# A change to a kernel

A Trainium2 kernel in raw Bass. Each change is traced through the code before it is run; then its result is given, and at the end why.

## The inputs

From the reference program:

~~~python
D_MODEL = 2048
BATCH = 1
SEQ = 256
DEPTH = 2
DEC_BATCH = 8
DEC_SEQ = 1
PAST_LEN = 2048
PAGE_SIZE = 128
N_A_LAYERS = DEPTH // 2
N_B_LAYERS = DEPTH - N_A_LAYERS
RMS_EPS = 1e-6
D_POOL = D_MODEL
POOL_WINDOWS = (2, 4, 8, 16)
N_POOL_GROUPS = len(POOL_WINDOWS)
POOL_GROUP_DIM = D_POOL // N_POOL_GROUPS
POOL_STATE = max(POOL_WINDOWS) - 1
HEAD_DIM = 128
DIL_PATTERNS = ((128, 1), (512, 4), (2048, 16))
N_DIL_GROUPS = len(DIL_PATTERNS)
HEADS_PER_GROUP = D_MODEL // 256
N_KV_HEADS = HEADS_PER_GROUP // 2
KV_DIM = N_KV_HEADS * HEAD_DIM
DIL_BLOCK = 128
MAX_WINDOW = max(w for w, _ in DIL_PATTERNS)
N_MEM = 256
MEM_HEADS = 4
MEM_HEAD_DIM = 128
MEM_DIM = MEM_HEADS * MEM_HEAD_DIM
D_FF = -(-8 * D_MODEL // (3 * 256)) * 256
kernel_name = 'yoco_pool_dilated_mem_decoder_step'
~~~

The reference program's inputs, by name, type and shape:

~~~text
x_prompt: float32 [1, 256, 2048]
x_sample: float32 [8, 1, 2048]
mem_prompt: float32 [1, 256, 2048]
state_pool: float32 [1, 8, 15, 2048]
cache_win_k: float32 [8, 2048, 4, 128]
cache_win_v: float32 [8, 2048, 4, 128]
cache_mem_k: float32 [2, 8, 256, 4, 128]
cache_mem_v: float32 [2, 8, 256, 4, 128]
norm_mix: float32 [2, 2048]
norm_mem_q: float32 [2, 2048]
norm_mem_kv: float32 [2, 2048]
norm_ffn: float32 [2, 2048]
pool_w_in: float32 [1, 2048, 2048]
pool_w_group: float32 [1, 4, 512, 512]
pool_scale: float32 [1, 2048]
pool_w_out: float32 [1, 2048, 2048]
norm_kv: float32 [2048]
w_k_shared: float32 [2048, 512]
w_v_shared: float32 [2048, 512]
dil_w_q: float32 [1, 2048, 3072]
dil_w_o: float32 [1, 1024, 2048]
mem_w_q: float32 [2, 2048, 512]
mem_w_k: float32 [2, 2048, 512]
mem_w_v: float32 [2, 2048, 512]
mem_w_o: float32 [2, 512, 2048]
ffn_w_gate: float32 [2, 2048, 5632]
ffn_w_up: float32 [2, 2048, 5632]
ffn_w_down: float32 [2, 5632, 2048]
norm_final: float32 [2048]
~~~

## The kernel

This version passes the check below. Parts that the changes do not touch are left out, as marked.

~~~python
from contextlib import ExitStack
import numpy as np
import concourse.bass as bass
from concourse import mybir
F32 = mybir.dt.float32
F32R = mybir.dt.float32r
ALU = mybir.AluOpType
ACT = mybir.ActivationFunctionType
AX = mybir.AxisListType
P = 128
D = 2048
DC = D // P
TP = 256
TS = 8
T = TP + TS
FF = 5632
FC = FF // P
MEMD = 512
NH_MEM = 4
KVH = 4
NG = 3
NH = 8
# ... lines 23 to 29 left out
BLK = 2048
NSPLIT = 4
PARTS = (16, 16, 12)
GAIN = {"memkv": (0, 16), "mix": (32, 48), "memq": (64, 80), "ffn": (96, 112), "kv": (128,), "final": (144,),
        "scale": (160,)}
PHASES = [
# ... lines 36 to 38 left out
    ("mq0", 4, 2), ("mo0", 4, 8),
# ... lines 40 to 42 left out
    ("mq1", 4, 2), ("mo1", 4, 8),
# ... lines 44 to 46 left out
N0, G0 = {}, {}
_n = _g = 0
for _name, _nb, _ni in PHASES:
    N0[_name], G0[_name] = _n, _g
# ... lines 51 to 61 left out
CACHED_SLOT = dict(CACHED)
CACHED_LAND, _c = {}, [0] * 15
for _k, _s in CACHED:
    _c[_s] += 32 if _k == ("state", 0) else 16
    CACHED_LAND[_k] = _c[_s]
H0 = {"p": 0, "z": 8, "m0": 16, "f0": 21, "dil": 43, "m1": 55, "f1": 60}
GEN = {"memkv0": 0, "mix0": 1, "memq0": 2, "ffn0": 3, "kv": 4, "mix1": 5, "memq1": 6, "ffn1": 7}
E0 = {"m0": 0, "dil": NH_MEM + 2, "m1": NH_MEM + 2 + NH + KVH}
SC0 = {"m0": 0, "dil": TS, "m1": TS + 4 * KVH}
VU0 = {"m0": 0, "dil": TS, "m1": TS + 4 * KVH}
STORED = [64, 64, 128, 128, 192, 192]
GAINS_IN = 16 * 7
XHI = {"memkv0": 0, "mix0": 1}
XS0 = {"memq0": 0, "ffn0": 16, "kv": 32, "mix1": 48, "memq1": 64, "ffn1": 80}
# ... lines 76 to 78 left out
def trunk(nc, a, o):
    (y_p, y_s, pool_p, pool_s, wk_p, wv_p, k_s, v_s, mem_k_p, mem_v_p) = o
    ctx = ExitStack()
    with ctx:
# ... lines 83 to 86 left out
        with nc.sbuf_tensor("whi", [P, NSPLIT, BLK], F32R) as whi:
            pass
        whi_flat = sb("whi_flat", [P, NSPLIT, BLK])
        with nc.sbuf_tensor("wlo", [P, NSPLIT, BLK], F32R) as wlo:
            pass
        raw = sb("raw", [P, NSPLIT, BLK])
        kx = sb("kx", [P, 2 * BLK])
# ... lines 94 to 103 left out
        mKT = sb("mKT", [P, 2, NH_MEM, TP])
        mV = sb("mV", [P, 2, 2, MEMD])
        kv_flat = sb("kv_flat", [P, KVH * T + 2 * MEMD])
        KT = kv_flat[:, 0:KVH * T].rearrange("p (h t) -> p h t", h=KVH)
        V = kv_flat[:, KVH * T:KVH * T + 2 * MEMD].rearrange("p (c k) -> p c k", c=2)
# ... lines 109 to 121 left out
        qm = att[:, 0:4 * T].rearrange("p (h t) -> p h t", h=NH_MEM)
        NJ = P + 1
        def sample_keys():
            return kx[:, 0:TS * NG * NJ].rearrange("p (g b j) -> p g b j", g=NG, b=TS)
        def sample_values_at(kv, g, b):
            if kv == KVH - 1:
                home, at = xs_flat, 1152 + g * 1024
            elif g == 0:
                home, at = (kx, TS * NG * NJ) if b < TS - 1 else (tmp, 2064 - (TS - 1) * P)
            else:
                home, at = ((mKT[:, 0].rearrange("p h t -> p (h t)"), mV[:, 0].rearrange("p c k -> p (c k)"))[g - 1], 0)
            return home, at + b * P
        memory_rows_in, memory_rows_turned = kx[:, 0:BLK], kx[:, BLK:2 * BLK]
        m_turned = nc.dram_tensor("m_turned", (2 * 4 * BLK, P), F32, kind="Internal").ap()
        rows_in, rows_turned = kx[:, 0:NG * MEMD], kx[:, NG * MEMD:2 * NG * MEMD]
        k_turned = nc.dram_tensor("k_turned", (NG * MEMD, TS * P), F32, kind="Internal").ap()
        def KTm(b):
            home, at = ((kx, 0), (att, 4 * T), (kx, BLK), (hA_flat, 8 * T))[b // 2]
            return home[:, at + (b % 2) * 1024:at + (b % 2 + 1) * 1024].rearrange("p (h j) -> p h j", h=NH_MEM)
        QzD = att[:, 3168:3552].rearrange("p (k g b c) -> p k g b c", k=KVH, g=NG, b=TS)
        QzM = att[:, 3936:4064].rearrange("p (b h c) -> p b h c", b=TS, h=NH_MEM)
# ... lines 143 to 158 left out
        VT = att[:, 2048:2048 + 4 * T].rearrange("p (h t) -> p h t", h=KVH)
        S = tmp[:, 0:1152]
        def scores_of(h):
            return (xs_flat[:, 0:768], xs_flat[:, 768:1152]) if h == NH - 1 else (S[:, 0:768], S[:, 768:1152])
# ... lines 163 to 170 left out
        PTzM = tmp[:, 1808:2064].rearrange("p (k b h c) -> p k b h c", k=2, b=TS, h=NH_MEM)
# ... lines 172 to 175 left out
        Vsm = sq[0:TS, :, :].rearrange("p m t -> p (m t)")[:, 0:MEMD]
        sq_flat = sq[:, :, :].rearrange("p m t -> p (m t)")
        Vrep = sq_flat[:, 0:MEMD]
# ... lines 179 to 185 left out
        half_used = sem("half_used")
# ... lines 187 to 191 left out
        h_ready = sem("h_ready")
# ... lines 193 to 196 left out
        sq_ready, sq_added = sem("sq_ready"), sem("sq_added")
# ... lines 198 to 201 left out
        nb_ready, e_ready, p_ready = sem("nb_ready"), sem("e_ready"), sem("p_ready")
# ... lines 203 to 205 left out
        memory_keys_in = [sem(f"memory_keys_in{i}") for i in range(4)]
# ... lines 207 to 209 left out
        rows_landed, keys_blocked, keys_stored = sem("rows_landed"), sem("keys_blocked"), sem("keys_stored")
# ... lines 211 to 219 left out
        heads_turned, heads_copied, heads_out, heads_high = (sem("heads_turned"), sem("heads_copied"), sem("heads_out"),
                                                             sem("heads_high"))
        inverse_ready, scales_ready = sem("inverse_ready"), sem("scales_ready")
# ... lines 223 to 230 stand in the diff
            return following
        def kcols(w, k0, nk, c0, nco):
# ... lines 233 to 237 left out
        def weight_source(n):
# ... lines 239 to 250 left out
            if name[:2] == "mq":
                return pair_block(a["mem_w_q"][int(name[2])], i // 2, i % 2)
            if name[:2] == "mo":
# ... lines 254 to 258 left out
            if name == "dq":
                hp, g = divmod(i // 2, NG)
                return kcols(a["dil_w_q"][0], 8 * (i % 2), 8, (g * NH + 2 * hp) * P, 256)
# ... lines 262 to 275 left out
        def cached(key, j=0):
            s = CACHED_SLOT[key]
            if key[0] == "mem":
                return hA_flat[:, key[1] * BLK:(key[1] + 1) * BLK]
            if key == ("x", 0):
                return tmp[:, 0:BLK]
            if key == ("x", 1):
                return kv_flat[:, 0:BLK]
# ... lines 284 to 287 left out
            if key[0][0] == "m":
                home, at = {5: (hA_flat, 8 * T), 9: (kv_flat, 0), 10: (kx, BLK)}.get(s, (xs_flat, s * BLK))
                return home[:, at:at + BLK]
# ... lines 291 to 312 left out
        def landed(eng, n, half, more=0):
            eng.wait_ge(raw_in[n % NSPLIT][half], more * 4 + 16 * (n // NSPLIT + 1))
        def half_block(buf, n, half):
            return buf[:, n % NSPLIT, half * BLK // 2:(half + 1) * BLK // 2]
        def by_columns(n):
            name = [p for p, nb, _ in PHASES if nb and N0[p] <= n][-1]
            return name in ("grp", "mo0", "mo1", "f0d2", "f1d2", "doa", "dob")
        xg = xs_flat[:, 0:DC * T].rearrange("p (m t) -> p m t", m=DC)
        def output_item(k):
# ... lines 322 to 325 left out
            at = 2 * j if c == 1 else 2 * (g % 2)
            src = banks[0:rows, at:at + 2, :].rearrange("p b c -> p (b c)")
            return rows, dst[:, 1024 * j:1024 * (j + 1)], src, Rc[0:rows, c:c + 1]
# ... lines 329 to 335 stand in the diff
                        for i in (1, 3):
                            load_cached(eng, (f"mv{l}", i))
                src = weight_source(n)
                nk = src.shape[1]
                for half in range(2):
                    if n >= NSPLIT:
                        eng.wait_ge(half_used, 2 * (n - NSPLIT) + (2 if by_columns(n - NSPLIT) else 1 + half))
                    ks = slice(half * nk // 2, (half + 1) * nk // 2)
                    eng.dma_start(raw_as(n % NSPLIT, nk)[:, ks, :], src[:, ks, :]).then_inc(raw_in[n % NSPLIT][half], 16)
            def loop_blocks(name, turns, per, source):
# ... lines 346 to 348 left out
                with eng.Fori(peeled, turns) as i:
                    for j in range(per):
                        n = N0[name] + j
                        src = source(i, j)
                        for half in range(2):
                            eng.wait_ge(half_used, 2 * per * i + 2 * (n - NSPLIT) + 1 + half)
# ... lines 355 to 398 left out
        def _(eng):
            at = [0]
            following = counter()
# ... lines 402 to 407 left out
            def upto(n):
                while at[0] <= min(n, NBLOCKS - 1):
                    hi(at[0])
                    at[0] += 1
# ... lines 412 to 421 left out
            def softmax_exp(parts):
                following(eng, nb_ready)
# ... lines 424 to 436 left out
            def squares(gen, j, g):
                q = SQ0[gen]
                eng.wait_ge(acc_free, g + 1)
                if j > 1 or j and q:
                    eng.wait_ge(sq_added, 8 * q + j - 1)
                nc.scalar.activation((sq if j else ssq)[:, :, :], x[:, 2 * j:2 * j + 2, :], ACT.Square).then_inc(sq_ready, 1)
            def high_tiles(gen, m0, g=None):
                if g is not None:
                    eng.wait_ge(acc_free, g + 1)
                for m in (m0, m0 + 1):
                    c = gain_column(gen, m)
                    nc.scalar.activation(xs[:, m, 0, :], x[:, m, :], ACT.Copy, scale=gains[:, c:c + 1]).then_inc(xs_high, 1)
                if g is not None:
                    squares(gen, m0 // 2, g)
            def high_items(gen, l):
                upto(N0[f"mo{l}"] + 3)
                for i in range(4):
                    for j in range(2):
                        high_tiles(gen, 4 * i + 2 * j, G0[f"mo{l}"] + 2 * i + j)
                    if i:
                        upto(N0[f"mo{l}"] + min(i + 3, 5))
            def memory_queries(l):
                upto(N0[f"mq{l}"] + 2)
                root(STAT[f"memq{l}"])
                upto(N0[f"mq{l}"] + 3)
            def mem_attention(l):
                mo = N0[f"mo{l}"]
                sc = 2 * (G0[f"mq{l}"] % 2)
# ... lines 465 to 473 left out
                def head_high(h):
                    eng.wait_ge(heads_out, 4 * l + h + 1)
                    src = acc[:, 2 * ((G0[f"mq{l}"] + 1) % 2) + 1, 0:TP] if h % 2 else ab[:, 3, 0:TP]
                    nc.scalar.activation(hA[:, h, 0, 0:TP], src, ACT.Copy).then_inc(heads_high, 1)
                upto(mo)
# ... lines 479 to 485 stand in the diff
                head_exp(3)
                head_high(1)
# ... lines 488 to 495 stand in the diff
                for part in range(3):
                    n, g, turns = N0[f"f{l}g{part}"], G0[f"f{l}g{part}"], PARTS[part] // 2
# ... lines 498 to 512 left out
                    if part < 2:
# ... lines 514 to 517 left out
                        at[0] = nd + 18
                    else:
                        at[0] = n + 4 * turns + 2
            def rows_sum(c, piece, pieces):
# ... lines 522 to 524 left out
                w, col = BLK // pieces, (0, 1, 4)[c + piece]
# ... lines 526 to 547 left out
            at[0] = 1
# ... lines 549 to 584 left out
            eng.wait_ge(half_used, 2 * (N0["memk0"] + 4))
# ... lines 586 to 592 left out
            for gi in range(4):
                upto(N0["grp"] + gi + 2)
                for j in range(2):
                    g = G0["grp"] + 2 * gi + j
                    eng.wait_ge(half_used, 2 * (N0["grp"] + gi) + 1 + j)
# ... lines 598 to 617 left out
            for m in range(0, DC, 2):
                if m % 8 == 0:
                    eng.wait_ge(half_used, 2 * (N0["vsh"] + 3 + m // 8))
# ... lines 621 to 625 left out
            def dil_exp(h):
                c = 2 * (h == NH - 1)
# ... lines 628 to 638 left out
            def last_scales(h):
                eng.wait_ge(inverse_ready, h - 5)
                for i in range(2):
                    d = 12 + 2 * (h == NH - 1) + i
                    last = nc.scalar.activation(scales[:, i, :], ident[:, :], ACT.Copy, scale=small[:, d:d + 1])
                last.then_inc(scales_ready, 1)
            def last_probabilities(h):
                eng.wait_ge(last_turned, h - 5)
                nc.scalar.copy(PT[:, :], ab[:, 1 if h == NH - 1 else 3, 0:384]).then_inc(last_copied, 1)
            def last_head(h):
                eng.wait_ge(last_out, h - 5)
                nc.scalar.activation(hA[:, h, 0, 0:TP], ab[:, 1 if h == NH - 1 else 3, 0:TP], ACT.Copy).then_inc(last_high, 1)
# ... lines 651 to 681 left out
                    eng.wait_ge(rms_ready, 1)
                rows, dst, src, r = output_item(k)
                nc.scalar.activation(dst, src, ACT.Copy, scale=r).then_inc(y_out[1], 1)
# ... lines 685 to 691 stand in the diff
                if g >= 2:
                    eng.wait_ge(acc_free, more + (g - 1))
            def products(out, s, col, tile, first, last):
# ... lines 695 to 701 left out
            def htile(k, width=T):
                h, k = (hA, k) if k < 8 else (hB, k - 8)
                return h[:, k, 0, 0:width], h[:, k, 1, 0:width]
            def xs_wait(gen):
# ... lines 706 to 711 stand in the diff
                    for k in range(8):
                        if k % 4 == 0:
                            block_ready(n + i, k // 4, nmore)
# ... lines 715 to 719 left out
                        if k % 4 == 3:
                            last.then_inc(half_used, 1)
# ... lines 722 to 734 left out
            def quad_item(n, g, nb, tile, ready, after_first=None):
                for i in range(nb):
                    block_ready(n + i, 1)
                    for m in range(4):
                        if i == 0 and m % 2 == 0:
                            item_free(g + m // 2)
                        for k in range(4):
                            if m == 0 and ready is not None:
                                ready(4 * i + k)
                            last = products(acc[:, 2 * ((g + m // 2) % 2) + m % 2, 0:T], (n + i) % NSPLIT,
                                            k * 512 + m * P, tile(4 * i + k), i == k == 0, i == nb - 1 and k == 3)
                        if m % 2 == 1:
                            last.then_inc(half_used, 1)
            def value_phase(name, tile, ready, after=None, after_block=0):
                n, g = N0[name], G0[name]
                item_free(g)
                for i in range(4):
# ... lines 752 to 762 left out
                    for k in range(4):
# ... lines 764 to 769 left out
                        if k % 2 == 1:
                            last.then_inc(half_used, 1)
# ... lines 772 to 793 left out
            def statistics(gen):
                q = SQ0[gen]
                eng.wait_ge(sq_added, 8 * (q + 1))
# ... lines 797 to 804 left out
            def mem_attention(l):
                n, g = N0[f"mq{l}"], G0[f"mq{l}"]
                h0 = H0[f"m{l}"]
                sc, vo = 2 * (g % 2), 2 * ((g + 1) % 2)
                def scores(h):
                    eng.wait_ge(acc_free, g + h // 2 + 1)
                    if h >= 2:
                        eng.wait_ge(e_ready, E0[f"m{l}"] + h - 1)
                    for q in range(2):
                        last = mm(ab[:, h % 2, q * TP:(q + 1) * TP], qm[:, h, q * P:(q + 1) * P], mKT[:, l, h, :],
# ... lines 815 to 821 stand in the diff
                                                       Pm[:, h % 2, q, k * P:(k + 1) * P], ident[:, :])
                    last.then_inc(heads_turned, 1)
                def weigh(h):
                    eng.wait_ge(heads_copied, 4 * l + h + 1)
                    if h >= 2:
                        eng.wait_ge(h_ready, h0 + h - 1)
                    out = acc[:, vo + 1, 0:TP] if h % 2 else ab[:, 3, 0:TP]
                    for k in range(2):
                        last = mm(out, mV[:, l, k, h * P:(h + 1) * P], PTm[:, k, :], start=k == 0, stop=k == 1)
                    last.then_inc(heads_out, 1)
                def sample_scores(q):
                    eng.wait_ge(qz_ready, l + 1)
                    for i in (2 * q, 2 * q + 1):
                        eng.wait_ge(memory_keys_in[i], 64 * (l + 1))
                    for h in range(NH_MEM):
                        for b in range(4 * q, 4 * q + 4):
                            r = 32 * (b % 4)
                            last = mm(acc[r:r + NH_MEM, sc + q, 0:TP], QzM[:, b, h, :], KTm(b)[:, h, :],
                                      start=h == 0, stop=h == NH_MEM - 1)
# ... lines 841 to 847 stand in the diff
                def sample_values(q, between=None):
                    following(eng, pt_ready)
                    for i in range(2 * q, 2 * q + 2):
                        cached_landed(eng, (f"mv{l}", i))
                    for k in range(2):
                        for h in range(NH_MEM):
                            for b in range(4 * q, 4 * q + 4):
                                rows = cached((f"mv{l}", b // 2)).rearrange("p (b k c) -> p b k c", b=2, k=2)
                                r = 32 * (b % 4)
                                last = mm(acc[r:r + NH_MEM, vo + q, 0:P], PTzM[:, k, b, h, :],
                                          rows[:, b % 2, k, h * P:(h + 1) * P], start=k == h == 0, stop=k == 1 and h == NH_MEM - 1)
                                if k == 1 and h == NH_MEM - 1:
# ... lines 860 to 862 left out
                def turn_outputs(q):
                    following(eng, os_ready)
                    nc.tensor.transpose(ab[:, q, TP:TP + P], Os[:, q, :], ident[:, :]).then_inc(t_ready, 1)
                pair_item(n, g, 2, xtile, xs_wait(f"memq{l}"), after_first=lambda: statistics(f"memq{l}"))
                pair_item(n + 2, g + 1, 2, xtile,
                          halves={0: lambda: (scores(0), scores(1)), 2: lambda: turn_probabilities(0)})
                weigh(0)
# ... lines 870 to 887 stand in the diff
                eng.wait_ge(acc_free, G0["dq"] + 3 * (h // 2) + 3)
                if h == 0:
                    eng.wait_ge(side_free, SIDE["vt"] + 2)
                else:
                    eng.wait_ge(s_free, h)
                    if hh == 0:
                        eng.wait_ge(e_ready, E0["dil"] + 3 * kv)
# ... lines 895 to 900 left out
            def head_bank(h):
                return 1 if h == NH - 1 else 3
            def sample_bank(kv):
                return 2 if kv == KVH - 1 else 3
            def dil_turn(h):
                following(eng, p_ready)
                if h == NH - 1:
                    eng.wait_ge(s_free, NH)
                elif h:
                    eng.wait_ge(h_ready, hd + h + h // 2)
# ... lines 911 to 913 left out
            def dil_out(h):
                following(eng, pt_ready)
# ... lines 916 to 929 left out
            def dil_turn_samples(kv):
                following(eng, p_ready)
                if kv < KVH - 1:
                    eng.wait_ge(h_ready, hd + 3 * kv + 2)
# ... lines 934 to 936 left out
            def dil_sample_values(kv):
                following(eng, pt_ready)
                eng.wait_ge(*((values_landed, 64 * (kv + 1)) if kv < KVH - 1 else (last_values, 48)))
                for g in range(NG):
                    for q in range(2):
                        for i in range(4):
                            b = 4 * q + i
                            home, at = sample_values_at(kv, g, b)
                            last = mm(ab[32 * i:32 * i + 4, sample_bank(kv), 0:P], PTzD[:, g, b, :], home[:, at:at + P], start=g == q == 0, stop=g == NG - 1 and q == 1)
                            if g == NG - 1 and q == 1:
                                last.then_inc(v_used, 1)
            def dil_turn_outputs(kv):
                following(eng, os_ready)
                nc.tensor.transpose(ab[:, sample_bank(kv), P:2 * P], OsD, ident[:, :]).then_inc(t_ready, 1)
            def last_turn(h):
                bank = head_bank(h)
                upper, lower = ((xs_flat[:, 0:768], xs_flat[:, 768:1152]) if h == NH - 1 else (S[:, 0:768], S[:, 768:1152]))
                eng.wait_ge(scales_ready, h - 5)
                if h < NH - 1:
                    eng.wait_ge(h_ready, hd + h + h // 2)
# ... lines 957 to 966 left out
            def first_products(i):
# ... lines 968 to 970 left out
                for m in range(2 * (i % 2), 2 * (i % 2) + 2):
                    for k in range(4):
                        last = products(acc[:, 2 * (g % 2) + m % 2, 0:T], n % NSPLIT, k * 512 + m * P, htile(k), k == 0, k == 3)
                last.then_inc(half_used, 1)
            def second_products(i, k0, k1):
# ... lines 976 to 982 left out
                if k1 == 4:
                    last.then_inc(half_used, 1)
            def dil_last():
                eng.wait_ge(h_ready, hd + 6)
# ... lines 987 to 999 left out
                eng.wait_ge(h_ready, hd + 9)
# ... lines 1001 to 1006 left out
                eng.wait_ge(h_ready, hd + 12)
# ... lines 1008 to 1054 left out
            value_phase("memv1", htile, lambda k: eng.wait_ge(low_ready, k + 1))
            pair_phase("memk1", 2, 2, htile, width=TP)
# ... lines 1057 to 1060 left out
            for gi in range(4):
                quad_item(N0["grp"] + gi, G0["grp"] + 2 * gi, 1, lambda k, gi=gi: htile(4 * gi + k), h_wait(2 * gi))
            for j in range(8):
                pair_item(N0["wout"] + 2 * j, G0["wout"] + j, 2, htile, h_wait(H0["z"]) if j == 0 else None)
            def ffn(l):
                for part in range(3):
# ... lines 1067 to 1076 left out
                    base = H0[f"f{l}"] + sum(PARTS[:part]) // 2
                    if part < 2:
                        pair_loop(d_, 4, 2, htile, h_wait(base))
                    else:
                        for q in range(4):
# ... lines 1082 to 1090 stand in the diff
            def turn_shared(k, of, g):
                eng.wait_ge(acc_free, g + 2)
                side_turn(SIDE[k], [(P, 4 * c + h, P, of[:, h, c * P:(c + 1) * P]) for c in range(2) for h in range(KVH)])
            def turn_shared_samples(k, of):
                side_turn(SIDE[k] + 1, [(TS, h, P, of[:, h, TP:T]) for h in range(KVH)])
# ... lines 1096 to 1114 left out
            pair_phase("doc", 4, 1, htile)
            mem_layer(1)
            for k in range(6):
                c, j = divmod(k, 2)
                g = G0["y"] + k
                if k == 1:
                    eng.wait_ge(sq_added, 8 * SQ0["final"] + 6)
# ... lines 1122 to 1132 left out
                at = 2 * j if c == 1 else 2 * (g % 2)
                for m in range(8):
                    last = nc.tensor.transpose((ab if c == 1 else acc)[0:rows, at + m // 4, (m % 4) * P:(m % 4 + 1) * P],
# ... lines 1136 to 1138 left out
        def _(eng):
            v = nc.vector
            at = [0]
            following = counter()
# ... lines 1143 to 1147 left out
            def upto(n):
                while at[0] <= min(n, NBLOCKS - 1):
                    lo(at[0])
                    at[0] += 1
            def block_used(n, more=0, half=2):
                eng.wait_ge(half_used, more * 2 + (2 * n + half))
# ... lines 1154 to 1159 left out
            def rms(k, width=T, cols=0, signal=None):
# ... lines 1161 to 1169 left out
                eng.drain()
            def split_x(gain, m0, width=T):
                def dst(m, part):
                    return xs[:, m, part, 0:width]
                for m in (m0, m0 + 1):
                    v.tensor_scalar(dst(m, 0), x[:, m, 0:width], gains[:, gain + m:gain + m + 1], None, ALU.mult)
                eng.drain()
# ... lines 1177 to 1188 left out
            def final_tiles(m0):
                eng.drain()
# ... lines 1191 to 1194 left out
            def split_h(h, t, src, tn=2):
                v.tensor_copy(h[:, t, 0, :], src)
                eng.drain()
                v.tensor_tensor(h[:, t, 1, :], src, h[:, t, 0, :].bitcast(F32), ALU.subtract).then_inc(h_ready, 1)
# ... lines 1199 to 1212 left out
            eng.drain()
# ... lines 1214 to 1223 left out
            def diagonals(c0):
# ... lines 1225 to 1229 left out
                eng.drain()
# ... lines 1231 to 1243 left out
            def memory_keys_staged(l):
                eng.drain()
# ... lines 1246 to 1263 left out
            for m in range(DC):
# ... lines 1265 to 1267 left out
                if m == 3:
                    memory_turned(G0["memload2"], 1, 1)
                    eng.drain()
# ... lines 1271 to 1292 left out
            eng.drain()
# ... lines 1294 to 1317 left out
            eng.drain()
            for j in range(8):
# ... lines 1320 to 1333 left out
                eng.drain()
# ... lines 1335 to 1337 left out
                for i in range(gi + 1):
                    dst, first = (Ta, Tb)[i % 2], 2 * step - 1
                    v.tensor_tensor(dst[:, :, first:UP], src[:, :, first:UP], src[:, :, first - step:UP - step], ALU.add)
                    eng.drain()
# ... lines 1342 to 1345 left out
                eng.drain()
# ... lines 1347 to 1350 left out
                eng.drain()
                split_h(hA if j < 4 else hB, slice(2 * j % 8, 2 * j % 8 + 2), pooled)
                eng.drain()
# ... lines 1354 to 1360 left out
            eng.drain()
# ... lines 1362 to 1373 left out
            def maxima(parts):
                for in_, c, ax in parts:
                    v.tensor_reduce(small[:, c + 8:c + 9], in_, ax, ALU.max)
                eng.drain()
# ... lines 1378 to 1381 left out
            def inverses(c, n=2):
                following(eng, e_ready)
                v.reciprocal(small[:, c + 12:c + 12 + n], small[:, c + 4:c + 4 + n])
                eng.drain()
            def head_out(h, src):
                v.tensor_copy(hA[:, h, 0, 0:TP], src)
                eng.drain()
                v.tensor_tensor(hA[:, h, 1, 0:TP], src, hA[:, h, 0, 0:TP].bitcast(F32), ALU.subtract).then_inc(h_ready, 1)
            def samples_out(bank, heads, q):
# ... lines 1391 to 1393 left out
                eng.drain()
                return v.tensor_tensor(dst[1], src, dst[0].bitcast(F32), ALU.subtract)
            def mem_attention(l):
                g = G0[f"mq{l}"]
                n = N0[f"mq{l}"]
                mo = N0[f"mo{l}"]
# ... lines 1400 to 1402 left out
                def head_max(h):
                    following(eng, s_ready)
                    maxima([(ab[:, h % 2, q * TP:(q + 1) * TP], 2 * (h % 2) + q, AX.X) for q in range(2)])
                def head_probabilities(h):
# ... lines 1407 to 1410 left out
                    last.then_inc(p_ready, 1)
                def head_finish(h):
                    eng.wait_ge(heads_high, 4 * l + h + 1)
                    src = acc[:, 2 * ((g + 1) % 2) + 1, 0:TP] if h % 2 else ab[:, 3, 0:TP]
                    v.tensor_tensor(hA[:, h, 1, 0:TP], src, hA[:, h, 0, 0:TP].bitcast(F32), ALU.subtract).then_inc(h_ready, 1)
# ... lines 1416 to 1418 left out
                def samples_probabilities(q):
                    inverses(16 + q, 1)
                    v.tensor_scalar(PsM[:, q, :], PsM[:, q, :], small[:, 28 + q:29 + q], None, ALU.mult).then_inc(p_ready, 1)
                def samples_turned(q):
                    following(eng, t_ready)
                    cols = ab[:, q, 0:2 * P].rearrange("p (k m r) -> p k m r", k=2, r=32)
                    dst = PTzM.rearrange("p k b h c -> p k b (h c)")
                    for k in range(2):
                        last = v.tensor_copy(dst[:, k, 4 * q:4 * q + 4, 0:16:NH_MEM + 1], cols[:, k, :, 0:NH_MEM])
                    last.then_inc(pt_ready, 1)
# ... lines 1429 to 1439 left out
                upto(mo)
                head_max(0)
# ... lines 1442 to 1454 stand in the diff
                samples_max(0)
                samples_max(1)
# ... lines 1457 to 1471 stand in the diff
                for i in range(4):
                    for j in range(2):
                        block_used(N0[f"mo{l}"] + i, half=1 + j)
                        add_x(G0[f"mo{l}"] + 2 * i + j, 4 * i + 2 * j)
                        if i + j:
                            low_tiles(f"ffn{l}", 4 * i + 2 * j - 2)
                        if i == 0 and j == 0:
                            upto(N0[f"mo{l}"] + 3)
                        if i == 2 and j == 0:
                            upto(N0[f"mo{l}"] + 4)
                low_tiles(f"ffn{l}", DC - 2)
            def ffn(l, gen):
                for part in range(3):
                    n, g, turns = N0[f"f{l}g{part}"], G0[f"f{l}g{part}"], PARTS[part] // 2
                    e0 = 22 * l + sum(PARTS[:part]) // 2
                    def turn(i, h, t):
# ... lines 1488 to 1498 left out
                        eng.drain()
                        block_used(n + 3, 4 * i)
                        v.tensor_tensor(upF, banks(g + 1), siluF, ALU.mult).then_inc(acc_free, 1)
                        eng.drain()
                        split_h(h, t, upF)
                        eng.drain()
# ... lines 1505 to 1519 left out
                    if part < 2:
# ... lines 1521 to 1528 left out
                        eng.drain()
                        at[0] = nd + 18
                    else:
                        at[0] = n + 4 * turns + 2
# ... lines 1533 to 1554 left out
            eng.drain()
            v.transpose(stage, KT[:, :, 0:TP]).then_inc(rows_staged, 1)
            v.transpose(stage2[:, 0:KVH * 32], KT[:, :, T - 32:T]).then_inc(rows_staged, 1)
# ... lines 1558 to 1575 left out
            eng.drain()
            def dil_masked(h):
# ... lines 1578 to 1583 left out
                eng.drain()
# ... lines 1585 to 1588 left out
            def dil_probabilities(h):
# ... lines 1590 to 1594 left out
                eng.drain()
                for (src, w, o_) in ((upper, TP, 0), (lower, P, TP)):
                    v.tensor_tensor(Pn[:, o_:o_ + w], Pn[:, o_:o_ + w], src[:, 2 * w:3 * w], ALU.add)
                eng.drain()
                for i, (w, o_) in enumerate(((TP, 0), (P, TP))):
                    last = v.tensor_scalar(Pn[:, o_:o_ + w], Pn[:, o_:o_ + w], small[:, 12 + d + i:13 + d + i], None, ALU.mult)
                last.then_inc(p_ready, 1)
# ... lines 1602 to 1607 left out
            def dil_samples_max():
                eng.wait_ge(scored, SC0["dil"] + 4 * sampled[0] + 4)
                sampled[0] += 1
                maxima([(ab[:, 0, 0:NG * NJ], 16, AX.X)])
            def dil_samples_probabilities():
                inverses(16, 1)
                v.tensor_scalar(PsDf, PsDf, small[:, 28:29], None, ALU.mult).then_inc(p_ready, 1)
                eng.drain()
# ... lines 1616 to 1622 left out
            def dil_samples_rows(kv, bank=3):
                if kv == 0:
                    eng.wait_ge(vrep_in, 16 * TS)
                eng.wait_ge(v_used, VU0["dil"] + 4 * kv + 4)
                v.scalar_tensor_tensor(out=OsD, in0=Vrep[:, kv * P:(kv + 1) * P], scalar=small[:, 18:19],
                                       in1=ab[:, bank, 0:P], op0=ALU.mult, op1=ALU.add).then_inc(os_ready, 1)
            def dil_samples_out(kv, bank=3):
# ... lines 1630 to 1633 left out
                eng.drain()
                v.tensor_tensor(dst[1], src, dst[0].bitcast(F32), ALU.subtract).then_inc(h_ready, 1)
# ... lines 1636 to 1660 left out
            for hp in range(4):
                for j in range(6):
                    n, g = N0["dq"] + 6 * hp + j, G0["dq"] + 3 * hp + j // 2
                    upto(n + 2)
                    if j % 2:
# ... lines 1666 to 1668 left out
                        eng.drain()
# ... lines 1670 to 1680 left out
            def last_inverses(h):
                d = 12 + 2 * (h == NH - 1)
                following(eng, e_ready)
                v.reciprocal(small[:, d:d + 2], small[:, d - 8:d - 6]).then_inc(inverse_ready, 1)
            def last_finish(h):
                eng.wait_ge(last_high, h - 5)
                v.tensor_tensor(hA[:, h, 1, 0:TP], ab[:, 1 if h == NH - 1 else 3, 0:TP], hA[:, h, 0, 0:TP].bitcast(F32),
                                ALU.subtract).then_inc(h_ready, 1)
# ... lines 1689 to 1732 left out
        def _(eng):
            gp = nc.gpsimd
            def add_squares(gen):
                q = SQ0[gen]
# ... lines 1737 to 1746 stand in the diff
                count = 4 * l + i
                if count:
                    eng.wait_ge(keys_stored, 64 * count)
                src = a["cache_mem_k"][l, 2 * i:2 * i + 2]
                eng.dma_start(memory_rows_in.rearrange("p (b k c) -> p b k c", b=2, k=2),
                              src.rearrange("b (k p) h d -> p b k (h d)", p=P)).then_inc(rows_landed, 16)
            def store_memory_rows(l, i):
                eng.wait_ge(keys_blocked, 4 * l + i + 1)
# ... lines 1755 to 1770 stand in the diff
            def quadrant(rows, j, first=0, n=32):
                return rows[32 * j + first:32 * j + first + n, :]
            def store_keys(dst, rows, done):
# ... lines 1774 to 1790 left out
            turn_memory_rows(0, 0)
            for j in range(8):
# ... lines 1793 to 1807 stand in the diff
                turn_memory_rows(1, i)
                store_memory_rows(1, i)
            def natural_rows(of, g, cols, b):
                return of[b, PAST - WIN_KEYS * DILS[g]:PAST].rearrange("(p q) h d -> p q (h d)", q=DILS[g])[:, 0, cols]
            for b in range(TS):
                eng.wait_ge(keys_stored, 64 * (8 + b))
                for g in range(NG):
                    eng.dma_start(rows_in[:, g * MEMD:(g + 1) * MEMD], natural_rows(a["cache_win_k"], g, slice(0, MEMD), b)).then_inc(rows_landed, 16)
                eng.wait_ge(keys_blocked, 8 + b + 1)
                for j in range(4):
                    dst = k_turned.rearrange("(x t) (b j s) -> t b j x s", t=32, j=4, s=32)[:, b, j]
                    eng.dma_start(dst, quadrant(rows_turned, j).rearrange("t (x s) -> t x s", s=32)).then_inc(keys_stored, 16)
            def load_keys(kv):
                for g in range(NG):
                    src = k_turned[g * MEMD + kv * P:g * MEMD + (kv + 1) * P, :].rearrange("p (b j) -> p b j", j=P)
                    eng.dma_start(sample_keys()[:, g, :, 0:P], src).then_inc(keys_landed, 16)
            def load_values(kv):
                for g, d in enumerate(DILS):
                    src = a["cache_win_v"][:, PAST - WIN_KEYS * d:PAST, kv, :].rearrange("b (p q) d -> p q b d", q=d)[:, 0]
                    for b0, b1 in ((0, TS - 1), (TS - 1, TS)) if g == 0 and kv < KVH - 1 else ((0, TS),):
                        home, at = sample_values_at(kv, g, b0)
                        eng.dma_start(home[:, at:at + (b1 - b0) * P].rearrange("p (b d) -> p b d", d=P),
                                      src[:, b0:b1]).then_inc(values_landed if kv < KVH - 1 else last_values, 16)
            eng.wait_ge(keys_stored, 64 * (8 + TS))
# ... lines 1832 to 1838 left out
            for j in range(4):
                eng.dma_start(k_s[:, 0, :, 32 * j:32 * j + 32],
                              quadrant(stage2, j, 32 - TS, TS)[:, 0:KVH * 32].rearrange("b (h d) -> b h d", h=KVH)).then_inc(stored[1], 16)
# ... lines 1842 to 1846 left out
            for b in range(TS):
                r = 32 * (b % 4) + 2 * (b // 4)
                src = v_s[b, 0].rearrange("(o k) d -> o (k d)", o=1).to_broadcast([2, MEMD])
                eng.dma_start(Vrep[r:r + 2, :], src).then_inc(vrep_in, 16)
            for kv in range(KVH - 1):
                eng.wait_ge(scored, SC0["dil"] + 4 * kv + 4)
                load_keys(kv + 1)
                if kv < KVH - 2:
                    eng.wait_ge(v_used, VU0["dil"] + 4 * kv + 4)
# ... lines 1856 to 1864 stand in the diff
            add_squares("final")
            eng.wait_ge(out_done, 16 * 4)
# ... lines 1867 to 1873 left out
_OUTS = [(1, TP, D), (TS, 1, D), (1, 1, NST, D), (1, TS, NST, D), (1, TP, KVH, P), (1, TP, KVH, P), (TS, 1, KVH, P),
         (TS, 1, KVH, P), (2, 1, TP, NH_MEM, P), (2, 1, TP, NH_MEM, P)]
# ... lines 1876 to 1897 left out
~~~

## The check

Each version is built for the chip and then run in the instruction-level simulator with its race detector on. The run must end, and the outputs must be finite and agree with the reference within bounds. A version can fail by a data race, a semaphore race, a deadlock, NaN or inf, wrong values, a read of memory that it has not written, or a refusal by the build. The simulator fills memory that was never written with NaN and refuses most reads of bytes that still belong to an earlier tile.

## Change 1, to the kernel above

~~~diff
--- before.py
+++ after.py
@@ -223,8 +223,8 @@
         last_turned, last_copied, last_out, last_high = sem("last_turned"), sem("last_copied"), sem("last_out"), sem("last_high")
         rows_staged = sem("rows_staged")
         vrep_in = sem("vrep_in")
-        def counter():
-            seen = {}
+        def counter(seen=None):
+            seen = dict(seen or {})
             def following(eng, which):
                 seen[which.name] = seen.get(which.name, 0) + 1
                 eng.wait_ge(which, seen[which.name])
@@ -329,7 +329,26 @@
         block = ctx.enter_context(nc.Block())
         @block.sync
         def _(eng):
+            def load_memory_keys(l, i):
+                for b in (2 * i, 2 * i + 1):
+                    for k in range(2):
+                        at = (4 * l + i) * BLK + (2 * (b % 2) + k) * MEMD
+                        eng.dma_start(KTm(b)[:, :, k * P:(k + 1) * P],
+                                      m_turned[at:at + MEMD, :].rearrange("(h d) j -> d h j", d=P)).then_inc(memory_keys_in[i], 16)
             def load_block(n):
+                if n == N0["mo0"] + 1:
+                    eng.wait_ge(keys_stored, 64 * 4)
+                    eng.wait_ge(half_used, 2 * N0["mq0"])
+                    for i in range(4):
+                        load_memory_keys(0, i)
+                if n == N0["mq1"] + 1:
+                    eng.wait_ge(keys_stored, 64 * 8)
+                    eng.wait_ge(h_ready, H0["m1"])
+                    for i in range(3):
+                        load_memory_keys(1, i)
+                if n == N0["mo1"] + 1:
+                    eng.wait_ge(half_used, 2 * N0["mq1"])
+                    load_memory_keys(1, 3)
                 for l in range(2):
                     if n == N0[f"mo{l}"] + 3:
                         eng.wait_ge(half_used, 2 * (N0[f"mq{l}"] + 4))
@@ -479,7 +498,6 @@
                 head_exp(0)
                 head_exp(1)
                 head_copied(0)
-                upto(mo + 1)
                 head_copied(1)
                 head_high(0)
                 head_exp(2)
@@ -488,8 +506,9 @@
                 head_copied(2)
                 samples_exp(0)
                 samples_exp(1)
+                head_high(2)
+                upto(mo + 1)
                 head_copied(3)
-                head_high(2)
                 head_high(3)
                 upto(mo + 2)
             def ffn(l):
@@ -685,7 +704,7 @@
         @block.tensor
         def _(eng):
             mm = nc.tensor.matmul
-            following = counter()
+            following = counter({p_ready.name: E0["dil"]})
             def block_ready(n, half, more=0):
                 eng.wait_ge(lo_ready, more * 2 + (2 * n + half + 1))
             def item_free(g, more=0):
@@ -706,6 +725,8 @@
                 return lambda k: eng.wait_ge(xs_ready, 16 * GEN[gen] + k + 1)
             def h_wait(base):
                 return lambda k: eng.wait_ge(h_ready, base + k // 2 + 1) if k % 2 == 0 else None
+            def head_wait(base):
+                return lambda k: eng.wait_ge(h_ready, base + 4 + k // 3) if k in (0, 3) else None
             def pair_item(n, g, nb, tile, ready=None, nmore=0, gmore=0, width=T, after_first=None, halves=None):
                 item_free(g, gmore)
                 for i in range(nb):
@@ -815,7 +836,7 @@
                                   start=True, stop=True)
                     last.then_inc(s_ready, 1)
                 def turn_probabilities(h):
-                    following(eng, p_ready)
+                    eng.wait_ge(p_ready, E0[f"m{l}"] + h + 1)
                     for k in range(2):
                         for q in range(2):
                             last = nc.tensor.transpose(ab[:, 2, k * TP + q * P:k * TP + (q + 1) * P],
@@ -841,7 +862,7 @@
                             if h == NH_MEM - 1:
                                 last.then_inc(scored, 1)
                 def turn_samples(q):
-                    following(eng, p_ready)
+                    eng.wait_ge(p_ready, E0[f"m{l}"] + NH_MEM + q + 1)
                     for k in range(2):
                         last = nc.tensor.transpose(ab[:, q, k * P:(k + 1) * P], PsM[:, q, k * P:(k + 1) * P], ident[:, :])
                     last.then_inc(t_ready, 1)
@@ -870,18 +891,18 @@
                 turn_probabilities(1)
                 scores(2)
                 scores(3)
+                weigh(1)
                 sample_scores(0)
-                weigh(1)
+                turn_probabilities(2)
                 sample_scores(1)
-                turn_probabilities(2)
                 weigh(2)
-                turn_probabilities(3)
-                weigh(3)
                 turn_samples(0)
                 turn_samples(1)
                 sample_values(0)
                 sample_values(1, lambda: turn_outputs(0))
+                turn_probabilities(3)
                 turn_outputs(1)
+                weigh(3)
             hd = H0["dil"]
             def dil_scores(h):
                 a_, hh, kv = (h // 2) % 2, h % 2, h // 2
@@ -1082,9 +1103,8 @@
                             quad_item(N0[d_] + 3 * q, G0[d_] + 2 * q, 3, htile, h_wait(base) if q == 0 else None)
             def mem_layer(l):
                 mem_attention(l)
-                eng.wait_ge(h_ready, H0[f"m{l}"] + 5)
                 for i in range(4):
-                    quad_item(N0[f"mo{l}"] + i, G0[f"mo{l}"] + 2 * i, 1, htile, None)
+                    quad_item(N0[f"mo{l}"] + i, G0[f"mo{l}"] + 2 * i, 1, htile, head_wait(H0[f"m{l}"]) if i == 0 else None)
                 ffn(l)
             mem_layer(0)
             pair_phase("ksh", 2, 2, xtile, xs_wait("kv"), after_first=lambda: statistics("kv"))
@@ -1442,13 +1462,12 @@
                 head_max(1)
                 head_probabilities(0)
                 head_probabilities(1)
-                upto(mo + 1)
                 queries(1)
                 eng.drain()
                 v.tensor_copy(QzM.rearrange("p b h c -> p (h c) b")[:, 0:16:NH_MEM + 1, :], qm[:, :, TP:T]).then_inc(qz_ready, 1)
-                head_finish(0)
                 head_max(2)
                 head_max(3)
+                head_finish(0)
                 head_probabilities(2)
                 head_finish(1)
                 head_probabilities(3)
@@ -1457,15 +1476,16 @@
                 samples_probabilities(0)
                 samples_probabilities(1)
                 samples_turned(0)
+                samples_turned(1)
                 head_finish(2)
-                head_finish(3)
-                samples_turned(1)
+                upto(mo + 1)
                 samples_rows(0)
                 following(eng, t_ready)
                 samples_out(ab[:, 0, TP:TP + P], NH_MEM, 0)
                 samples_rows(1)
                 following(eng, t_ready)
                 samples_out(ab[:, 1, TP:TP + P], NH_MEM, 1).then_inc(h_ready, 1)
+                head_finish(3)
                 upto(mo + 2)
             def mem_layer(l):
                 mem_attention(l)
@@ -1737,10 +1757,9 @@
                 for j in range(1, 7 if gen == "final" else 8):
                     eng.wait_ge(sq_ready, 8 * q + j + 1)
                     gp.tensor_tensor(ssq[:, :, :], ssq[:, :, :], sq[:, :, :], ALU.add).then_inc(sq_added, 1)
-                    eng.drain()
+                    eng.wait_ge(sq_added, 8 * q + j)
                 if gen != "final":
                     gp.tensor_tensor(ssq[:, 0, :], ssq[:, 0, :], ssq[:, 1, :], ALU.add).then_inc(sq_added, 1)
-                    eng.drain()
             def taken(g):
                 eng.wait_ge(acc_free, g + 1)
             def turn_memory_rows(l, i):
@@ -1755,16 +1774,7 @@
                 rows = m_turned[(4 * l + i) * BLK:(4 * l + i + 1) * BLK, :].rearrange("(x t) (j s) -> t j x s", t=32, s=32)
                 for j in range(4):
                     eng.dma_start(rows[:, j], quadrant(memory_rows_turned, j).rearrange("t (x s) -> t x s", s=32)).then_inc(keys_stored, 16)
-            def load_memory_keys(l, i):
-                for b in (2 * i, 2 * i + 1):
-                    for k in range(2):
-                        at = (4 * l + i) * BLK + (2 * (b % 2) + k) * MEMD
-                        eng.dma_start(KTm(b)[:, :, k * P:(k + 1) * P],
-                                      m_turned[at:at + MEMD, :].rearrange("(h d) j -> d h j", d=P)).then_inc(memory_keys_in[i], 16)
             def load_memory_rows(l):
-                eng.wait_ge(half_used, 2 * N0[f"mq{l}"])
-                for i in (3,) if l else (1, 2, 3):
-                    load_memory_keys(l, i)
                 eng.wait_ge(half_used, 2 * (N0[f"mq{l}"] + 4))
                 for i in (0, 2):
                     load_cached(eng, (f"mv{l}", i))
@@ -1793,15 +1803,12 @@
                 if j:
                     eng.wait_ge(sq_ready, j + 1)
                     gp.tensor_tensor(ssq[:, :, :], ssq[:, :, :], sq[:, :, :], ALU.add).then_inc(sq_added, 1)
-                    eng.drain()
+                    eng.wait_ge(sq_added, j)
                 if j % 2 == 0:
                     store_memory_rows(0, j // 2)
                     if j < 6:
                         turn_memory_rows(0, j // 2 + 1)
             gp.tensor_tensor(ssq[:, 0, :], ssq[:, 0, :], ssq[:, 1, :], ALU.add).then_inc(sq_added, 1)
-            eng.drain()
-            eng.wait_ge(keys_stored, 64 * 4)
-            load_memory_keys(0, 0)
             load_memory_rows(0)
             add_squares("ffn0")
             for i in range(4):
@@ -1856,9 +1863,6 @@
                 else:
                     eng.wait_ge(half_used, 2 * (N0["doa"] - 1))
                 load_values(kv + 1)
-            eng.wait_ge(h_ready, H0["m1"])
-            for i in range(3):
-                load_memory_keys(1, i)
             add_squares("memq1")
             load_memory_rows(1)
             add_squares("ffn1")
~~~

### Trace

1. Hunks in order.
   - `counter(seen=None)` may start from given counts.
   - `load_memory_keys` moves to the sync queue, called from `load_block` at blocks mo0+1, mq1+1 and mo1+1. It touches kx, att, hA_flat, m_turned and `memory_keys_in`.
   - Scalar: `upto(mo + 1)` and `head_high(2)` are placed before `head_copied(3)`.
   - Tensor: the counter is seeded `{p_ready.name: E0["dil"]}`.
   - Tensor: `head_wait` is new.
   - Tensor: `turn_probabilities` and `turn_samples` wait for absolute p_ready values based on E0.
   - Tensor: memory attention is reordered, with weigh(3) last; mem_layer takes `head_wait`.
   - Vector: `samples_turned(1)` moves earlier, `head_finish(3)` goes last, and `upto(mo + 1)` and `head_finish(0)` move.
   - GpSimd: drains after adds become `sq_added` waits or go; the key loads leave this queue.

2. Sync loads, layer 0. Each buffer i takes 2 samples x 2 halves = 4 DMAs of 16, which is 64, and `sample_scores` waits 64*(l+1). At mo0+1 the queue waits `keys_stored` 256, so all four turned row sets, and therefore the reads of kx, are complete. It then waits `half_used` 2*N0["mq0"], the wait the removed GpSimd lines had for i = 1..3. Can this starve the attention? Blocks mq0..mq0+3 and mo0 come earlier in the queue, and the scores need nothing later. No cycle shows.

3. Sync loads, layer 1. At mq1+1 it waits `keys_stored` 512 and `h_ready` 55 before i = 0..2. The old GpSimd queue waited the same h_ready. H0["m1"] = 55 counts all twelve dilated outputs. i = 3 still waits `half_used` 2*N0["mq1"]. The move keeps both guards.

4. GpSimd adds. The running sum in ssq is read back by the next add. `eng.wait_ge(sq_added, 8 * q + j)` waits for add j itself, since each earlier generation makes 8 increments. In the first-generation loop the wait is j, matching q = 0. These are completion waits, which the Trainium skill page on GPSIMD asks for between dependent Pool instructions.

5. `head_wait(16)`: k = 0 waits 16+4 = 20 and k = 3 waits 21. Vector order is now finish(0), finish(1), finish(2), the samples' single increment, finish(3). At 20, heads 0..2 and all sample columns are ready; at 21, head 3 is. The tiles read match.

6. PSUM in the new order: `sample_values(1)` writes `acc[.., vo + 1, 0:P]`, the bank of weigh(1) and weigh(3). Does it overwrite head 1 too early? It needs pt_ready from `samples_turned(1)`, which vector issues after `head_finish(1)`, itself behind `heads_high`. Both reads of head 1 precede it. weigh(3) then reuses the bank after `turn_outputs(1)`, which follows os_ready of `samples_rows(1)`, the reader of that bank. The bank is safe.

7. Bank ab[2]: turn_probabilities(2) comes after weigh(1), which waits heads_copied 4l+2. turn_probabilities(3) comes after weigh(2), which waits 4l+3. Each transpose follows the previous copy-out. On scalar, `head_high(2)` waits heads_out 4l+3, so weigh(2) has read PTm before `head_copied(3)` refills it.

8. p_ready in layer 0. Vector increments: heads 0..3 give 1..4, samples give 5 and 6. The tensor waits are 0+h+1 = 1..4 and 0+4+q+1 = 5, 6. turn_samples(0) at 5 now precedes turn_probabilities(3) at 4; vector issues probabilities 3 earlier, so both arrive. The dilated part starts its `following` from E0["dil"] = 6, so its first wait is 7. That agrees.

9. p_ready in layer 1. E0["m1"] = 6 + 8 + 4 = 18, a constant that the code uses for e_ready. Does p_ready also stand at 18 when layer 1 begins? Its printed dilated increments are `last.then_inc(p_ready, 1)` in `dil_probabilities(h)` and the one in `dil_samples_probabilities()`. Four KV heads give 4 sample increments. So the question is whether eight heads pass through `dil_probabilities`.

10. The last two heads, 6 and 7, have their own path. `last_inverses(h)` does `following(eng, e_ready)` and a reciprocal that increments `inverse_ready`. `last_scales` waits `inverse_ready, h - 5`, which is 1 for h = 6 and 2 for h = 7, and increments `scales_ready`. `last_turn(h)` waits `scales_ready, h - 5`, not p_ready. Copies and outputs go through last_copied, last_out and last_high. This path consumes e_ready and replaces the inverses and scaling of `dil_probabilities`. If `dil_probabilities` were called too, the head's e_ready would be followed twice, assuming its unprinted start takes the inverses as the samples do.

11. The call sites on vector (lines 1689 to 1732) are left out. From the printed lines, six heads and four samples increment p_ready: 10, not 12. e_ready gains 12, which is what E0 counts. So p_ready enters layer 1 at 6 + 10 = 16. The old tensor code counted its own calls and was immune to this difference.

12. Layer 1 by hand. `turn_probabilities(0)` waits 18+0+1 = 19. Vector's head_probabilities(0) and (1) bring p_ready to 17 and 18. The next increment, head_probabilities(2), lies after `head_max(2)`, which follows s_ready from scores(2). On the tensor queue scores(2) comes after turn_probabilities(0) and turn_probabilities(1). Tensor waits for 19, and vector waits for scores(2) at 18.

13. Can anything else lift p_ready? The printed increments are only those of heads, samples and dilated heads, all on vector, whose queue is stopped at head_max(2) (or earlier, at head_finish). Since vector now issues head_finish(0) after head_max(2), the stop is at head_max(2). The cycle is closed.

14. Weighing: loads, head_wait, banks and GpSimd adds hold. The fault is the E0["m1"] base, two above the count that p_ready can have, on every schedule. It rests on the last-head path standing in for `dil_probabilities`, which the printed functions show though their calls are unprinted. The forecast is that layer 0 runs and the kernel stops in layer 1's memory attention, with tensor and vector waiting on each other.

Verdict before the run: it deadlocks (chance of passing: 22 in 100).

### Result

The version deadlocked.

~~~text
DeadlockException: Deadlock detected!
simulate(): machine quiescent with 53 timeline(s) still parked — deadlock:
  core 0 I-10681: parked on SemWait { wait: SyncWait { sync_type: semaphore, id: 140, ant_name: Some("p_ready"), wait_mode: sem_ge_imm, wait_value: Some(19), wait_reg: None }, receive_overhead_ns: 29 }
  core 0 I-10699
~~~

## Trying a fix

Steps 9 to 12 found this fault. The one whole entry, I-10681 (the next is cut), parks on p_ready >= 19, which is E0["m1"] + 0 + 1 in turn_probabilities(0) of layer 1. The count likely enters at 16 and reaches 18. No other printed p_ready wait uses that base.

~~~diff
--- before.py
+++ after.py
@@ -225,5 +225,5 @@
         vrep_in = sem("vrep_in")
         def counter(seen=None):
-            seen = dict(seen or {})
+            seen = {} if seen is None else seen
             def following(eng, which):
                 seen[which.name] = seen.get(which.name, 0) + 1
@@ -705,5 +705,6 @@
         def _(eng):
             mm = nc.tensor.matmul
-            following = counter({p_ready.name: E0["dil"]})
+            awaited = {p_ready.name: 0}
+            following = counter(awaited)
             def block_ready(n, half, more=0):
                 eng.wait_ge(lo_ready, more * 2 + (2 * n + half + 1))
@@ -826,4 +827,6 @@
             def mem_attention(l):
                 n, g = N0[f"mq{l}"], G0[f"mq{l}"]
+                p0 = awaited[p_ready.name]
+                awaited[p_ready.name] += NH_MEM + 2
                 h0 = H0[f"m{l}"]
                 sc, vo = 2 * (g % 2), 2 * ((g + 1) % 2)
@@ -837,5 +840,5 @@
                     last.then_inc(s_ready, 1)
                 def turn_probabilities(h):
-                    eng.wait_ge(p_ready, E0[f"m{l}"] + h + 1)
+                    eng.wait_ge(p_ready, p0 + h + 1)
                     for k in range(2):
                         for q in range(2):
@@ -863,5 +866,5 @@
                                 last.then_inc(scored, 1)
                 def turn_samples(q):
-                    eng.wait_ge(p_ready, E0[f"m{l}"] + NH_MEM + q + 1)
+                    eng.wait_ge(p_ready, p0 + NH_MEM + q + 1)
                     for k in range(2):
                         last = nc.tensor.transpose(ab[:, q, k * P:(k + 1) * P], PsM[:, q, k * P:(k + 1) * P], ident[:, :])
~~~

The base becomes the tensor queue's own tally: 0 in layer 0, then 6, then one more for each dilated turn, so layer 1 likely waits 17 to 22. Four heads and two samples still advance it by six, and the new order keeps its absolute offsets. The risk is a race that the deadlock hid, in layer 1's moved key loads or the GpSimd adds. Layer 0 ran through the same order, which favours a pass. Chance of passing: 80 in 100.

The patched version passed the check.

The pass confirms that the base of 18 was the fault, and that no race or second deadlock lay behind it in the check; the patched version was not run on a chip. The patch cures the fault: layer 1 again waits by the tensor queue's own tally, with no order added. It gives up only the fixed base and the counter seed; every move of the change stays. That the tally is exactly 16 rests on left-out call sites. The try is wrong that no other printed `p_ready` wait uses that base: `turn_samples` of layer 1 waited from `E0["m1"]` too, for 23 and 24, and the patch moves those waits as well.

## Why change 1 failed

A wait for at least a count can pass only if increments of that same semaphore that add up to at least that count can come without depending on the wait. The rule comes from the code. Before the change, `following` advanced the tensor queue's own count once per wait, so heads that never wait on `p_ready` could not shift it. A chip would hang too (not run): the Trainium skill's page on debugging hangs names unsatisfiable semaphore waits as a usual cause.

The trace in hindsight. The forecast was right, and steps 9 to 12 decided it. Two side points are off. Steps 12 and 13 stop vector at `head_max(2)`, but `turn_probabilities(0)` is called inside `pair_item(n + 2, ...)`, before that item's last half, so vector more likely stops earlier, at `queries(1)`, which likely needs that item's products (its body is not printed); the cycle closes either way. Step 4 states the GPSIMD rule too widely: the page asks for the wait where a different core wrote the partitions, and these adds stay on the same ones. Step 11 rested on left-out lines: the call sites of `dil_probabilities` and `last_inverses` are not printed, so six heads was an inference from the two functions. The result and the pass of the patched version show that the tally lies below 18, not that it is exactly 16. Step 12 also leaned on the unprinted body of `head_probabilities`, of which only `last.then_inc(p_ready, 1)` shows. The doubts that steps 2 to 7 closed are consistent with the patched version, which keeps those lines.

To carry over. When a running semaphore count is replaced by an absolute base, recount the increments of that very semaphore along every path, special-cased last heads included, rather than borrow the base made for a different semaphore.
